# A change to a kernel

A Trainium2 kernel in raw Bass. Each change is traced through the code before it is run; then its result is given, and at the end why.

## The inputs

From the reference program:

~~~python
D_MODEL = 1024
BATCH = 1
SEQ = 256
DEPTH = 2
GRID_W = 64
CTX_LEN = 256
N_HEADS_A = 4
DH_A = 64
DV_A = 2 * DH_A
WIDTH_A = N_HEADS_A * DV_A
N_HEADS_B = 4
DK_B = 64
DV_B = 64
WIDTH_BK = N_HEADS_B * DK_B
WIDTH_B = N_HEADS_B * DV_B
FN_GROUPS = 4
FN_GROUP_DIM = 64
WIDTH_C = FN_GROUPS * FN_GROUP_DIM
MIX_WIDTH = WIDTH_A + WIDTH_B + WIDTH_C
PROJ_SIZES = (WIDTH_A, WIDTH_A, WIDTH_A, WIDTH_BK, WIDTH_BK, WIDTH_BK, WIDTH_B, WIDTH_B, WIDTH_C)
PROJ_WIDTH = 3 * WIDTH_A + 3 * WIDTH_BK + 2 * WIDTH_B + WIDTH_C
D_FF = 2816
CONV_W = 3
Q_BLOCK = 128
CHUNK = 64
ROPE_BASE = 10000.0
EPS = 1e-6
N_MIXERS = 2
CONV_EXPAND = 2
CONV_WIDTH = D_MODEL * CONV_EXPAND
CONV_K = 3
HEAD_DIM = 64
HEADS_PER_GROUP = D_MODEL // HEAD_DIM
DILATED_GROUPS = ((128, 1), (512, 4), (2048, 16))
N_GROUPS = len(DILATED_GROUPS)
ATTN_WIDTH = HEADS_PER_GROUP * HEAD_DIM
QKV_COLS = N_GROUPS * 3 * ATTN_WIDTH
BLOCK = 128
N_BUCKETS = 32
MAX_DISTANCE = 2048
N_CONV_LAYERS = (DEPTH + 1) // 2
def setup_inputs(seed=0):
    out = dict(first_inputs(seed))
    for name, value in second_inputs(seed + 1).items():
        if name != "x":
            out[name + "_2"] = value
    return out
def setup_inputs(seed=0):
    import zlib
    import numpy as np
    out = dict(_drawn_inputs(seed))
    spreads = {}
    factors = {'lam_qk': 4.407,
     'subln_w': 3.04,
     'hgrn_norm_w': 6.316,
     'conv_b': 4.745,
     'attn_norm_2': 2.802,
     'attn_q_gain_2': 6.793,
     'attn_k_gain_2': 6.529}
    for name, (base, spread) in spreads.items():
        noise = np.random.default_rng([zlib.crc32(name.encode()), seed]).standard_normal(out[name].shape)
        drawn = base * np.exp(spread * noise) if base else spread * noise
        out[name] = __import__('jax').numpy.asarray(drawn.astype(out[name].dtype))
    for name, factor in factors.items():
        out[name] = (out[name] * factor).astype(out[name].dtype)
    return out
~~~

## The kernel

This version passes the check below. Parts that the changes do not touch are left out, as marked.

~~~python
import math
from contextlib import ExitStack
import numpy as np
import concourse.bass as bass
from concourse import mybir
F32 = mybir.dt.float32
F32R = mybir.dt.float32r
U8 = mybir.dt.uint8
ALU = mybir.AluOpType
ACT = mybir.ActivationFunctionType
AX = mybir.AxisListType
P = 128
DM = 1024
KT = DM // P
# ... lines 15 to 77 left out
def constants():
# ... lines 79 to 92 left out
    means = np.kron(two, np.ones((64, 64))).astype(np.float32)
    wide = np.concatenate([ident, ident[::-1], sel.reshape(P, -1), means, dft_seq, dft_cos, dft_sin, rotate_matrix(), cos, sin,
# ... lines 95 to 101 left out
    for g, dil in enumerate((1, 4, 16)):
# ... lines 103 to 105 left out
class Signal:
    def __init__(self, sem, keys):
        self.sem = sem
        self.count = {k: i + 1 for i, k in enumerate(keys)}
    def after(self, key):
        return self.count[key]
# ... lines 112 to 117 left out
def program(nc, A, wide_c, mask_c, hot_c, tab_c, out):
# ... lines 119 to 121 left out
    def sem(name):
        return ctx.enter_context(nc.semaphore(name))
    with ctx:
# ... lines 125 to 149 left out
        HH = ht_hi[:, :].rearrange("p (k n) -> p k n", k=KT)
        HL = ht_lo[:, :].rearrange("p (k n) -> p k n", k=KT)
# ... lines 152 to 180 left out
        means = part(wide, 128)
# ... lines 182 to 189 left out
        BIAS = [*(bias_old[:, b, :, :] for b in range(2)),
                *(ht_b[:, b:b + 768].rearrange("p (g n) -> p g n", g=NG) for b in (0, 768))]
        NBIAS = len(BIAS)
        MASK = masks[:, :].rearrange("p (l n) -> p l n", l=MASKS)
        pos = [0]
        def sm(n):
            return part(small, n, pos)
        ssq, rstd, EPS_COL = sm(4), sm(4), sm(1)
        modt = sm(128).rearrange("p (l m k s) -> p l m k s", l=2, m=4, k=KT)
        nscale = sm(16).rearrange("p (k s) -> p k s", k=KT)
        hw = sm(128).rearrange("p (l n) -> p l n", l=2)
        lam2 = sm(4).rearrange("p (l a) -> p l a", l=2)
        neglam = sm(2)
        amax = sm(4).rearrange("p (b c) -> p b c", b=2)
        asum = sm(4).rearrange("p (b c) -> p b c", b=2)
        arec = sm(6).rearrange("p (b c) -> p b c", b=3)
        ossq, orstd = sm(2), sm(2)
        hssq, hrstd = sm(16).rearrange("p (t h) -> p t h", t=4), sm(16).rearrange("p (t h) -> p t h", t=4)
        minus_half = sm(4)
        bred, bmax, bsum, brec = sm(3), sm(3), sm(3), sm(3)
        rows = scr[:, 0:640].rearrange("p (c n) -> p c n", c=5)
        lam_rows = scr[:, 640:1152].rearrange("p (l a n) -> p l a n", l=2, a=4)
        lam_tmp = scr[:, 1152:1216]
        lb_rows = scr[:, 2048:3072].rearrange("p (l n) -> p l n", l=2)
        XE = [scr[:, 0:2048].rearrange("p (q l n) -> p q l n", q=2, l=8),
              ht_r[:, 0:2048].rearrange("p (q l n) -> p q l n", q=2, l=8)]
        KTT = scr[:, 2048:2560].rearrange("p (b q n) -> p b q n", b=2, q=2)
        ACC = scr[:, 2560:3584].rearrange("p (d a h n) -> p d a h n", d=2, a=2, h=2)
        ST = [scr[:, 3584:3840].rearrange("p (q n) -> p q n", q=2), ht_r[:, 3592:3848].rearrange("p (q n) -> p q n", q=2)]
        SE = ht_r[:, 2048:2568].rearrange("p (b n) -> p b n", b=2)
        KD = ht_r[:, 2568:3080].rearrange("p (b n) -> p b n", b=2)
        rope_t = mg[:, 2048:2560].rearrange("p (b n) -> p b n", b=2)
        FS = mg[:, 0:1024].rearrange("p (f n) -> p f n", f=2)
        YT4 = mg[:, 1024:1536].rearrange("p (f n) -> p f n", f=2)
        wf = scr[:, 3072:3584].rearrange("p (f n) -> p f n", f=2)
        E2 = ht_b[:, 2048:4096].rearrange("p (b c n) -> p b c n", b=2, c=2)
        AT = arena[:, 6144:7168].rearrange("p (b n) -> p b n", b=2)
        ON = ht_r[:, 3080:3336].rearrange("p (b n) -> p b n", b=2)
        o_squares = ht_r[:, 3336:3592].rearrange("p (b n) -> p b n", b=2)
        wo_t = scr[:, 0:1024].rearrange("p (b n) -> p b n", b=2)
        START_HOME = [*(arena[:, SLOT * n:SLOT * (n + 1)] for n in range(6)), ht_b[:, 0:SLOT], ht_b[:, SLOT:2 * SLOT]]
        EXTRA = {(0, 18): 4, (0, 19): 8}
        extra_home = arena[:, 2 * SLOT:3 * SLOT]
        extra_rows = mg[:, 3072:3584].rearrange("p (b n) -> p b n", b=2)
        start_rows = ht_r[:, 0:2048].rearrange("p (b n) -> p b n", b=8)
        grow = mg[:, 3584:4096].rearrange("p (b n) -> p b n", b=2)
        cond = cond_t[:, 0:2 * KT].rearrange("p (k s) -> p k s", k=KT)
        n_t = scr[:, 1024:2048].rearrange("p (b n) -> p b n", b=2)
# ... lines 238 to 243 stand in the diff
        Y2 = ht_r[:, 0:2048].rearrange("p (t n) -> p t n", t=2)
        YT2 = mg[:, 0:2048].rearrange("p (k n) -> p k n", k=KT)
        hot = res[0:32 + NG, 0:384]
        tabx = res[0:32 + NG, 384:384 + NG * NH]
        vec = res[0:NG * NH, 512:512 + 384]
        vec_d = nc.dram_tensor("bias_rows", [NG * NH, 384], F32, kind="Internal").ap()
        slot_in = [sem(f"slot_in{i}") for i in range(SLOTS)]
        slot_part = sem("slot_read_part_way")
        read_at, parts_read = [], [0]
        full = sem("psum_full")
        taken = [sem(f"psum_taken{i}") for i in range(BANKS)]
        s_in, s_const = sem("residual_in"), sem("constants_in")
        extra_in = sem("extra_conditioning_weights_in")
        s_cond, s_scan_in, s_mask_in = sem("conditioning_in"), sem("scan_in"), sem("masks_in")
        start_in = [sem(f"start_weights_in{i}") for i in range(8)]
        s_first = sem("first_constants_in")
        s_scan = sem("scan_ready")
        s_small, s_eps, s_mask = sem("small_in"), sem("eps_ready"), sem("masks_ready")
        s_half = sem("minus_half_ready")
        s_lb = sem("bounds_in")
        s_wf = sem("fnet_in")
        s_gb = sem("gate_bias_in")
        s_fw = sem("final_weight_in")
        s_vec = sem("bias_rows_out")
        s_hot = sem("hot_in")
        s_bias = [sem(f"bias_in{i}") for i in range(NBIAS)]
        s_out = sem("result_out")
        vector_step, scalar_step, pool_step = sem("vector_step"), sem("scalar_step"), sem("pool_step")
        def S(name, keys):
            return Signal(sem(name), keys)
        NORMS = [("n1", 0), ("n2", 0), ("n1", 1), ("n2", 1), ("fn", 0), ("cn", 0), ("an", 0)]
        BEFORE = {("n2", 0): ("w_out", 0), ("n1", 1): ("w_down", 0), ("n2", 1): ("w_out", 1),
                  ("fn", 0): ("w_down", 1), ("cn", 0): ("final", 0)}
        def norm_tiles(N):
            return range(NT) if N in (("n1", 0), ("n2", 0), ("n1", 1)) else range(2, NT)
        nk = [(N, t) for N in NORMS for t in norm_tiles(N)]
        squared = S("row_squares", nk)
        row_scale = S("row_scale", nk)
        scaled = S("scaled", [k for k in nk if k[0] != ("fn", 0)])
        res_new = S("residual_new", [(*st, t) for st, first in ((("w_out", 0), 0), (("w_down", 0), 0), (("w_out", 1), 2), (("w_down", 1), 2), (("final", 0), 2))
                                     for t in range(first, NT)])
        c_ready, first_scale = sem("conditioning_padding_ready"), sem("first_norm_scale_ready")
        lam_sum, lam_exp = sem("lam_sum"), sem("lam_exp")
        lb_abs, lb_exp = sem("lb_difference"), sem("lb_logs")
        gate_keys = [(li, t) for li in range(DEPTH) for t in range(NT)]
        z_read = S("z_read", gate_keys)
        z_soft = S("z_softplus", range(DEPTH))
        b_gap = S("bound_gap", [1])
        b_soft = S("bound_softplus", [1])
        g_ready = S("g_ready", range(DEPTH))
        part_keys = [(li, part_) for li in range(DEPTH) for part_ in range(2)]
        g_high = S("g_high", part_keys)
        g_split = S("g_split", part_keys)
        k_ready = S("k_ready", part_keys)
        GATE_PARTS = (slice(0, 1), slice(1, NT))
        def gate_part_of(t):
            return min(t, 1)
        def units(li):
            out_ = []
            for f, b in ((0, 1), (1, 0), (2, 3), (3, 2)):
                out_ += [(0, f), (1, b)]
            return out_
        HGRN_STEPS = 20
        UN = [(li, i) for li in range(DEPTH) for i in range(8)]
        def is_full(li, i):
            return li == 0 or i >= 4
        z_ready = S("z_ready", [u for u in UN if is_full(*u)])
        kd_ready = S("kd_ready", [u for u in UN if u[1] < 6])
        rec_keys = [(li, t) for li in range(DEPTH) for t in (range(NT) if li == 0 else range(2, NT))]
        rec_sum = S("rec_sum", rec_keys)
        og_exp = S("og_exp", rec_keys)
        rec_ready = S("rec_ready", rec_keys)
        def att_units(li):
            return [(t, h) for t in (range(NT) if li == 0 else range(2, NT)) for h in range(NH_A)]
        AU = [(li, u) for li in range(DEPTH) for u in range(len(att_units(li)))]
        a_max = S("a_max", AU)
        a_exp = S("a_exp", AU)
        a_ready = S("a_ready", AU)
        o_sq = S("o_squared", AU)
        o_rs = S("o_scale", AU)
        o_done = S("o_scaled", AU)
        FK = [(li, f) for li in range(DEPTH) for f in range(FT)]
        f_mid = S("ff_centre", [(li, 2 * f2 + j, a) for li in range(DEPTH) for f2 in range(FT // 2) for a in range(2) for j in range(2)])
        f_exp = S("ff_silu", FK)
        f_out = S("ff_product", FK)
        CK = list(range(ET))
# ... lines 330 to 335 stand in the diff
        BU = [(2 * i + j, t) for i in range(NH // 2) for t in range(2) for j in range(2)]
        b_max = S("b_max", BU)
        b_exp = S("b_exp", BU)
        CONV_J = [(e, j) for e in range(ET // 2) for j in range(2)]
        col_loads = []
        ncol = [0]
        def column(rows_ap, n, halves=False):
            c0 = ncol[0]
            ncol[0] += n
            done = 0
            while done < n:
                c, r = divmod(c0 + done, P)
                m = min(n - done, P - r)
                col_loads.append((rows_ap[done:done + m, :], c, r, m, halves))
                done += m
            return c0
        def as_rows(ap):
            return ap.rearrange("(r n) -> r n", n=P)
        col = {"c": column(as_rows(A["c"].rearrange("a n -> (a n)")), 8), "cc": column(as_rows(A["c_ctx"]), 8)}
        for li in range(DEPTH):
            col["b_ada", li] = column(as_rows(A["b_ada"][li, :]), 48)
            col["n1", li] = column(as_rows(A["norm1_w"][li, :]), 8)
            col["n2", li] = column(as_rows(A["norm2_w"][li, :]), 8)
            col["subln", li] = column(A["subln_w"][li:li + 1, :], 1)
            for j in range(3):
                col["cw", li, j] = column(as_rows(A["conv_w"][li, j, :]), 2 * FT)
            col["cb", li] = column(as_rows(A["conv_b"][li, :]), 2 * FT)
        col["cn", 0] = column(as_rows(A["conv_norm_2"][0, :]), 8)
        col["an", 0] = column(as_rows(A["attn_norm_2"][0, :]), 8)
        for j in range(3):
            col["cw2", j] = column(as_rows(A["conv_w_2"][0, j, :]), ET)
        col["gain", 0] = column(A["attn_q_gain_2"][0, :, :], NG, True)
        col["gain", 1] = column(A["attn_k_gain_2"][0, :, :], NG, True)
        NCOL = ncol[0]
        assert NCOL <= 568
        small_ins = [(lam_rows.rearrange("p l a n -> p (l a n)"), A["lam_qk"].rearrange("l a n -> (l a n)").partition_broadcast(P)),
                     (hw.rearrange("p l n -> p (l n)"), A["hgrn_norm_w"].rearrange("l n -> (l n)").partition_broadcast(P))]
        cond_ins = [(rows[r:r + m, c, :], src) for src, c, r, m, _ in col_loads[0:2]]
        assert [(c, r, m) for _, c, r, m, _ in col_loads[0:2]] == [(0, 0, 8), (0, 8, 8)]
        for src, c, r, m, halves in col_loads[2:]:
            if halves:
                small_ins += [(rows[r:r + m, c, 0:64], src), (rows[r:r + m, c, 64:128], src)]
            else:
                small_ins.append((rows[r:r + m, c, :], src))
        def pcol(key, j=0):
# ... lines 381 to 398 left out
        def spread(stage, lj):
            slots, _ = FILL[stage]
            return slots[slots.index(lj) - 1:slots.index(lj)] if lj != slots[0] else []
# ... lines 402 to 417 left out
        for li in range(DEPTH):
            W = A["w_in"][li, :, :]
            for n, (name, h, c0) in enumerate(W_IN):
# ... lines 421 to 458 left out
        item = {key: n for n, (key, _) in enumerate(plan)}
        split_keys = [key for key in item if key[0] != "ada"]
        nth_split = {item[key]: m for m, key in enumerate(split_keys)}
# ... lines 462 to 480 left out
        def bank(key, n=512):
# ... lines 482 to 524 left out
        def _(pe):
# ... lines 526 to 595 left out
            def t_out(key, w, m, cs, c0=0, open_=True, close_=True, normed=None):
                o = open_group(key) if open_ else ps[:, group[key] % BANKS, :]
                wh, wl = halves(w, KT)
                for k in range(KT):
                    if normed is not None:
                        pe.wait_ge(ht_done.sem, ht_done.after((normed, k)))
                    last = product(o[:, c0:c0 + cs.stop - cs.start], (wh[:, k, m * P:(m + 1) * P], wl[:, k, m * P:(m + 1) * P]),
                                   (HH[:, k, cs], HL[:, k, cs]), k == 0, k == KT - 1)
                if close_:
                    last.then_inc(full, 1)
            def first_out(keys, w, cs, normed):
                outs = [open_group(key) for key in keys]
                wh, wl = halves(w, KT)
                for k in range(KT):
                    pe.wait_ge(ht_done.sem, ht_done.after((normed, k)))
                    for m, o in enumerate(outs):
                        last = product(o[:, 0:cs.stop - cs.start], (wh[:, k, m * P:(m + 1) * P], wl[:, k, m * P:(m + 1) * P]),
                                       (HH[:, k, cs], HL[:, k, cs]), k == 0, k == KT - 1)
                        if k == KT - 1:
                            last.then_inc(full, 1)
            def tok_out(key_of, name, tiles, n_of, c_of=cols_of):
                outs = {}
                for h in range(2):
                    wh, wl = halves(weights((*name, h)), 4)
                    for t in tiles:
# ... lines 621 to 623 left out
                        for k in range(4):
                            last = product(outs[t][:, 0:n], (HH[:, 4 * h + k, c_of(t)], HL[:, 4 * h + k, c_of(t)]),
# ... lines 626 to 630 left out
            def w_in(li):
# ... lines 632 to 634 left out
                def after():
                    for lj in fill(("w_in", li), n):
                        ada(*lj)
                        for before in spread(("w_in", li), lj):
                            ada_spread(*before)
                    for lj in last_spread(("w_in", li), n):
                        ada_spread(*lj)
                    for no, (lj, at_) in enumerate(EXTRA.items()):
                        if li == 0 and n == at_:
                            pe.wait_ge(extra_in, 16 * (no + 1))
                            quadrants(("ada", *lj), extra_home)
                        if li == 0 and n == at_ + 1:
                            ada_spread(*lj)
# ... lines 648 to 667 left out
                for t in live:
                    o = open_group(("uf", li, t))
                    for k in range(KT):
                        last = product(o[:, 0:256], (HH[:, k, cols_of(t)], HL[:, k, cols_of(t)]), (wh[:, k, :], wl[:, k, :]),
# ... lines 672 to 725 left out
            def hgrn(li):
# ... lines 727 to 751 left out
                def scores(i):
                    d, t = un[i]
                    b = i % 2
                    if is_full(li, i):
# ... lines 756 to 760 left out
                        for lp in (3, 0, 1, 2):
                            outs = [open_group(("S", li, i, lp, par)) for par in range(2)]
                            for lv in range(2):
                                level = 2 * lp + lv
                                for p in range(2):
                                    c = (lv * 2 + p) * P
                                    for par, o in enumerate(outs):
# ... lines 768 to 775 left out
                def states(i):
                    d, t = un[i]
                    b = i % 2
                    if is_full(li, i):
# ... lines 780 to 784 left out
                        for p in range(2):
                            for par, o in enumerate(outs):
# ... lines 787 to 791 left out
                            if i >= 2:
                                for par, o in enumerate(outs):
# ... lines 794 to 876 left out
            def rows_twice(name, live, c_of):
                for c in range(2):
                    outs = [open_group((*name, c, t)) for t in live]
                    for h in range(2):
                        wh, wl = halves(weights((*name, c, h)), 4)
                        for t, o in zip(live, outs):
                            for k in range(4):
                                if c == 0 and t == live[0] and k % 2 == 0:
                                    pe.wait_ge(part_lo.sem, part_lo.after(((*name, 0, 4 * h), k)))
                                last = product(o[:, :], (HH[:, 4 * h + k, c_of(t)], HL[:, 4 * h + k, c_of(t)]),
# ... lines 887 to 890 left out
            def rows_out(name, parts, live, c_of, total):
                for c in range(2):
                    outs = [open_group((*name, c, t)) for t in live]
                    for r0, nrow in parts:
                        key = (*name, c, r0)
                        wh, wl = halves(weights(key), 4)
                        b = 4 * (FS_KEYS.index(key) % 2)
                        for t, o in zip(live, outs):
                            for k in range(nrow):
# ... lines 900 to 902 left out
                                last = product(o[:, :], (HH[:, b + k, c_of(t)], HL[:, b + k, c_of(t)]),
# ... lines 904 to 926 left out
                rows_out(("w_down", li), DOWN, live, cols_of, FT)
            pe.wait_ge(s_first, 16)
            pe.wait_ge(s_cond, 32)
            o = open_group("cond")
            pe.transpose(o[:, 0:16], rows[0:16, 0, :], ident[0:16, 0:16]).then_inc(full, 1)
            pe.wait_ge(c_ready, 1)
            pe.wait_ge(*taken_after("cond"))
            for n in range(8):
                pe.wait_ge(start_in[n], 16)
                quadrants(("ada", 0, n), START_HOME[n])
                if n == 2:
                    pe.wait_ge(s_small, 16 * len(small_ins))
                    for c in range((NCOL + P - 1) // P):
                        m = min(P, NCOL - c * P)
                        o = open_group(("cols", c))
                        pe.transpose(o[:, 0:m], rows[0:m, c, :], ident[0:m, 0:m]).then_inc(full, 1)
                if n == 3:
                    ada_spread(0, 0)
                    ada_spread(0, 1)
                if n >= 3:
                    ada_spread(0, n - 1)
            ada_spread(0, 7)
            for li in range(DEPTH):
                norm(("n1", li))
                w_in(li)
                weave(hgrn(li), attention(li), mixer_steps(li), (), True)
                merge_rec(li)
                w_out(li)
                ffn(li)
            norm(("cn", 0))
            for e in range(ET // 2):
                for q in C_IN:
                    w = weights(("c_in", e, q))
                    if (e, q) == (0, C_IN[0]):
                        first_out([("c", j, q) for j in range(2)], w, slice(256, 512), ("cn", 0))
                    else:
                        for j in range(2):
                            t_out(("c", 2 * e + j, q), w, j, slice(256, 512))
                    release()
            o = open_group("vec")
            pe.wait_ge(s_hot, 48)
            pe.matmul(o[0:NG * NH, 0:384], tabx, hot, start=True, stop=True).then_inc(full, 1)
            rows_out(("c_out",), C_OUT, (2, 3), lambda t: slice(t * P, (t + 1) * P), ET)
# ... lines 970 to 978 stand in the diff
                    t_out(("qk", key), w, 0, slice(256, 512), close_=False, normed=("an", 0) if key == (0, 0, 0) else None)
                    t_out(("qk", key), w, 1, slice(256, 512), 256, open_=False)
                    release()
                    pend.append(key)
                    if len(pend) > 1:
                        mean_of(pend.pop(0))
                for c in range(2):
                    outs = [open_group(("v2", g, c, t), closes_next=False) for t in range(2)]
                    for h in range(2):
                        wh, wl = halves(weights(("a_in", g, 2, 2 * c + h)), 4)
                        for t, o in enumerate(outs):
                            cs = slice(256 + t * P, 256 + (t + 1) * P)
                            for k in range(4):
                                last = product(o[:, :], (HH[:, 4 * h + k, cs], HL[:, 4 * h + k, cs]), (wh[:, k, :], wl[:, k, :]),
                                               h == 0 and k == 0, h == 1 and k == 3)
                            if h == 1:
                                last.then_inc(full, closed(("v2", g, c, t)))
                        release(last if h == 0 else None)
                        if pend:
                            mean_of(pend.pop(0))
            for j in range(4):
                w = weights(("a_in", "z", 0, j))
                t_out(("z2", j), w, 0, slice(256, 512), close_=False)
                t_out(("z2", j), w, 1, slice(256, 512), 256, open_=False)
                release()
            pe.wait_ge(q_done.sem, q_done.after(QKEYS[-1]))
            for g in range(NG):
                for c in range(2):
                    for t in range(2):
                        pe.wait_ge(*taken_after(("v2", g, c, t)))
            U = len(BU)
            for st in range(U + 3):
                if st < U and st % 2 == 0:
                    t = BU[st][1]
                    n = (t + 1) * P
                    for part_, gs in enumerate(((0, 1), (2,))):
                        outs = [open_group(("s2", u, part_)) for u in (st, st + 1)]
                        for g in gs:
                            for u, o in zip((st, st + 1), outs):
                                h = BU[u][0]
                                r = slice(64 * (h % 2), 64 * (h % 2) + 64)
                                last = pe.matmul(o[:, g % 2 * 256:g % 2 * 256 + n], QK2[r, g, 0, h // 2, cols_of(t)],
                                                 QK2[r, g, 1, h // 2, 0:n], start=True, stop=True)
                                if g == gs[-1]:
                                    last.then_inc(full, 1)
                if 0 <= st - 2 < U:
# ... lines 1025 to 1027 left out
                    for part_, gs in enumerate(((0, 1), (2,))):
# ... lines 1029 to 1034 left out
                if 0 <= st - 3 < U:
# ... lines 1036 to 1041 left out
                    for j, (g, kt) in enumerate(blocks):
# ... lines 1043 to 1056 left out
        def _(sp):
# ... lines 1058 to 1074 left out
            for n, (key, src) in enumerate(plan):
# ... lines 1076 to 1097 left out
        def _(pool):
# ... lines 1099 to 1110 left out
                for t in (range(NT) if li == 0 else range(2, NT)):
                    pool.wait_ge(rec_sum.sem, rec_sum.after((li, t)))
                    root(hrstd[:, t, :], hssq[:, t, :]).then_inc(og_exp.sem, 1)
                for _ in range(4):
                    yield
            def att_roots(li):
                U = len(att_units(li))
                for st in range(U + 3):
                    u = st - 2
                    if not 0 <= u < U:
                        yield
                        continue
                    pool.wait_ge(o_sq.sem, o_sq.after((li, u)))
                    b = slice(u % 2, u % 2 + 1)
                    root(orstd[:, b], ossq[:, b], P).then_inc(o_rs.sem, 1)
                    yield
            def gate_bias(li, g):
                row = A["b_ada"][li, (2 + 3 * g) * DM:(3 + 3 * g) * DM]
                for s in range(2 if li == 0 else 1):
                    pool.dma_start(GB[:, s, :], row.partition_broadcast(P)).then_inc(s_gb, 16)
            pool.memset(minus_half, -0.5).then_inc(s_half, 1)
            pool.wait_ge(s_half, 1)
            pow_norm(("n1", 0))
            pool.wait_ge(full, full_after((("n1", 0), KT - 1)))
            gate_bias(0, 0)
            pool.dma_start(wf, A["w_fnet"][0, :, :].rearrange("(f p) n -> p f n", p=P)).then_inc(s_wf, 16)
            for li in range(DEPTH):
                weave(hgrn_roots(li), att_roots(li), mixer_steps(li))
                pow_norm(("n2", li))
                pool.wait_ge(res_new.sem, res_new.after(("w_out", li, NT - 1)))
                gate_bias(li, 1)
                if li == 0:
                    pow_norm(("n1", 1))
                    pool.wait_ge(res_new.sem, res_new.after(("w_down", li, NT - 1)))
                    gate_bias(1, 0)
                    pool.dma_start(lb_rows, A["lb_param"].rearrange("l d n -> l (d n)").partition_broadcast(P)).then_inc(s_lb, 16)
                    pool.dma_start(wf, A["w_fnet"][1, :, :].rearrange("(f p) n -> p f n", p=P)).then_inc(s_wf, 16)
            pool.dma_start(GB[:, 1, :], A["final_norm_w"].partition_broadcast(P)).then_inc(s_fw, 16)
            pool.dma_start(hot, hot_c).then_inc(s_hot, 16)
            pool.dma_start(tabx[0:32, :], A["rel_bias_2"]).then_inc(s_hot, 16)
            pool.dma_start(tabx[32:32 + NG, :], tab_c).then_inc(s_hot, 16)
            pow_norm(("fn", 0))
            pow_norm(("cn", 0))
            pool.wait_ge(*taken_after("vec"))
# ... lines 1155 to 1161 stand in the diff
                    pool.wait_ge(full, full_after(("z2", 3)))
                src = bass.AP(tensor=vec_d.tensor, offset=h * 384, ap=[[1, P], [NH * 384, NG], [1, 256]])
                pool.dma_start(BIAS[h % NBIAS], src).then_inc(s_bias[h % NBIAS], 16)
            for b in range(NBIAS):
                pool.wait_ge(s_bias[b], 16 * len(range(b, NH, NBIAS)))
        @block.scalar
        def _(act):
            line = Line()
            for dst, src in small_ins[1::2]:
                act.dma_start(dst, src).then_inc(s_small, 16)
            act.wait_ge(s_eps, 1)
            act.wait_ge(full, full_after("cond"))
            act.activation(cond.rearrange("p k s -> p s k"), bank("cond", 16).rearrange("p (s k) -> p s k", s=2),
                           ACT.Silu).then_inc(taken_of("cond"), 1)
            def evict(key, dst, n):
                act.wait_ge(full, full_after(key))
                act.activation(dst, bank(key, n), ACT.Copy).then_inc(taken_of(key), 1)
            next_slot = [0]
            def split_next():
                m = next_slot[0]
                if m == len(split_keys):
                    return
                next_slot[0] += 1
                n = item[split_keys[m]]
                used = plan[n][1].shape[1] * plan[n][1].shape[2]
                act.wait_ge(slot_in[n % SLOTS], 16 * (n // SLOTS + 1))
                if m >= HIGH:
                    act.wait_ge(*read_at[item[split_keys[m - HIGH]]])
                act.activation(hi_slot(n)[:, 0:used], slot(n)[:, 0:used], ACT.Copy).then_inc(hi_in.sem, 1)
            def split_to(last):
                while next_slot[0] < len(split_keys) and item[split_keys[next_slot[0]]] <= last:
                    split_next()
            def squares(N, tiles=None):
                for t in norm_tiles(N) if tiles is None else tiles:
                    if N == ("n1", 0):
                        if t == 0:
                            act.wait_ge(s_in, 32)
                    elif N == ("an", 0):
                        act.wait_ge(*taken_after(("c_out", 0, t)))
                        act.wait_ge(*taken_after(("c_out", 1, t)))
                    else:
                        act.wait_ge(res_new.sem, res_new.after((*BEFORE[N], t)))
                    act.activation(XS[:, t, :], RES[:, t, :], ACT.Square, scale=1.0 / 32.0,
                                   accum_out=ssq[:, t:t + 1]).then_inc(squared.sem, 1)
            def norm(N):
# ... lines 1207 to 1212 left out
                for k in range(KT):
# ... lines 1214 to 1224 left out
                    else:
                        act.activation(v[:, 256:512], x[:, 256:512], ACT.Copy, scale=pcol(N, k)).then_inc(taken_of((N, k)), 1)
                split_to(first_item(N) + SLOTS - 1)
            def ada(li, n):
                key = ("ada", li, n)
                act.wait_ge(full, full_after(key))
                act.activation(row_of(li, n), bank(key, 256), ACT.Copy).then_inc(taken_of(key), 1)
            def w_in(li):
# ... lines 1233 to 1240 left out
                for n, (name, h, _) in enumerate(W_IN):
                    if name in ("qa", "ka"):
                        X, l0 = (QA, lo) if name == "qa" else (KA, 0)
                        for m in range(2):
                            key = (name, li, 2 * h + m)
                            act.wait_ge(full, full_after(key))
                            act.activation(X[:, 2 * h + m, l0:512], bank(key, 512 - l0), ACT.Copy,
# ... lines 1248 to 1258 left out
                    elif name == "ihgh" and h:
                        if li == 0:
                            act.wait_ge(s_scan_in, 16)
                            act.activation(scan_r[:, :], scan[:, :], ACT.Copy).then_inc(s_scan, 1)
                        for t in range(NT):
# ... lines 1264 to 1267 left out
                            act.activation(IH[:, t, :], bank(key)[:, 0:256], ACT.Copy).then_inc(taken_of(key), 1)
# ... lines 1269 to 1310 left out
            def gate_high(li, part_):
                ts = GATE_PARTS[part_]
                act.activation(gate_part(li, 0)[:, ts, :], GL[:, ts, :], ACT.Copy).then_inc(g_high.sem, 1)
# ... lines 1314 to 1319 left out
            def fnet_rows(li, s):
                key = ("f3", li, s)
                act.wait_ge(full, full_after(key))
                act.activation(MT[:, 6:8, s * 256:(s + 1) * 256],
                               bank(key).rearrange("p (c n) -> p c n", c=2), ACT.Copy).then_inc(taken_of(key), 1)
            def hgrn(li):
# ... lines 1326 to 1343 left out
                def large_blocks(i):
# ... lines 1345 to 1355 left out
                    for lo, hi in pairs:
                        first = group[keys[lo]] % BANKS
                        src = ps[:, first:first + hi - lo, :]
                        for r, c, c0 in blocks:
                            ins = act.activation(ACC[r, d, lo:hi, :, c],
                                                 src[r, :, c0:c0 + 256].rearrange("p a (h n) -> p a h n", h=2)[:, :, :, c], ACT.Copy)
# ... lines 1362 to 1380 left out
            def merge_rec(li):
                for p in range(2):
# ... lines 1383 to 1385 left out
                    act.activation(MT[:, 4 + p, lo:512], bank(key)[:, lo:512], ACT.Copy).then_inc(taken_of(key), 1)
                act.wait_ge(*taken_after(("rec", li, 1)))
            def attention(li):
# ... lines 1389 to 1391 left out
                for st in range(U + 3):
# ... lines 1393 to 1412 left out
                    if 0 <= st - 2 < U:
# ... lines 1414 to 1422 left out
                        act.activation(ON[:, u % 2, :], bank(("av", li, u), P), ACT.Copy, scale=arec[:, u % 3, 0:1]).then_inc(taken_of(("av", li, u)), 1)
                    if 0 <= st - 3 < U:
# ... lines 1425 to 1427 left out
                        act.activation(MT[:, h, cols_of(t)], bank(("oT", li, u), P), ACT.Copy,
                                                           scale=pcol(("subln", li))).then_inc(taken_of(("oT", li, u)), 1)
                    yield
            def split_rows(X, key, n, r0, nrow, lo, last_read=None):
# ... lines 1432 to 1434 left out
                elif n >= 2:
                    act.wait_ge(*read_at[item[FS_KEYS[FS_KEYS.index(key) - 2]]])
                for k in range(0, nrow, 2):
                    act.activation(HH[:, b + k:b + k + 2, lo:lo + X.shape[2]], X[:, r0 + k:r0 + k + 2, :], ACT.Copy).then_inc(part_hi.sem, 1)
# ... lines 1439 to 1473 left out
                ada(0, n)
                if n == 2:
                    for c in range((NCOL + P - 1) // P):
                        m = min(P, NCOL - c * P)
                        evict(("cols", c), cols[:, c * P:c * P + m], m)
                    act.wait_ge(lam_sum, 2 * DEPTH)
                    act.activation(lam2, lam2, ACT.Exp).then_inc(lam_exp, 1)
                if 3 <= n < 7:
                    squares(("n1", 0), [n - 3])
            split_to(0)
            for li in range(DEPTH):
                norm(("n1", li))
                w_in(li)
                weave(hgrn(li), attention(li), mixer_steps(li))
                merge_rec(li)
                act.wait_ge(*taken_after(("oT", li, len(att_units(li)) - 1)))
                for n, r0 in enumerate((0, 4)):
                    lo = 0 if li == 0 else 256
                    split_rows(MT[:, :, lo:512], ("w_out", li, 0, r0), n, r0, 4, lo)
                act.wait_ge(full, full_after(("E", li, 7, 1, 1)))
                for n in range(4):
                    split_next()
                ffn(li)
            norm(("fn", 0))
            norm(("cn", 0))
            for e2 in range(ET // 2):
                for q in C_IN:
                    for j in range(2):
                        e = 2 * e2 + j
                        key = ("c", e, q)
                        if q in (1, 3):
                            act.wait_ge(full, full_after(key))
                        if q == 1:
                            if e >= 2:
                                act.wait_ge(c_out.sem, c_out.after(e - 2))
                            act.activation(CC[:, j, 0, :], bank(key, 256), ACT.Copy).then_inc(taken_of(key), 1)
                        if q == 3:
                            act.activation(CC[:, j, 1, :], bank(key, 256), ACT.Silu).then_inc(taken_of(key), 1)
                    if (e2, q) != (ET // 2 - 1, C_IN[-1]):
                        split_next()
            for n, (c, (r0, nrow)) in enumerate([(c, part) for c in range(2) for part in C_OUT]):
                act.wait_ge(c_out.sem, c_out.after(r0 + nrow - 1))
                split_rows(YC, ("c_out", c, r0), n, r0, nrow, 256, ("c", ET - 1, 0))
# ... lines 1517 to 1522 stand in the diff
                    n = QKEYS.index(key)
                    act.wait_ge(full, full_after(("ms", key)))
                    if n >= 4:
                        act.wait_ge(q_done.sem, q_done.after(QKEYS[n - 4]))
                    act.activation(RQ[:, n % 4, :], bank(("ms", key)), ACT.Ln, bias=EPS_COL).then_inc(taken_of(("ms", key)), 1)
                for key in four:
                    n = QKEYS.index(key)
                    act.wait_ge(*taken_after(("ms", key)))
                    act.activation(RQ[:, n % 4, :], RQ[:, n % 4, :], ACT.Exp, scale=-0.5).then_inc(q_rs.sem, 1)
            for g, a, j in A_IN:
                if g == "z":
                    key = ("z2", j)
                    act.wait_ge(full, full_after(key))
                    act.wait_ge(s_vec, 16)
                    act.activation(ZS[:, 2 * j:2 * j + 2, :], bank(key).rearrange("p (m n) -> p m n", m=2),
                                   ACT.Silu).then_inc(taken_of(key), 1)
                elif a < 2:
                    key = (g, a, j)
                    n = QKEYS.index(key)
                    act.wait_ge(full, full_after(("qk", key)))
# ... lines 1543 to 1548 stand in the diff
                        pend = pend[4:]
                elif j == 0 and pend:
                    scales_of(pend)
                    pend = []
                elif j % 2:
                    for t in range(2):
                        evict(("v2", g, j // 2, t), V2[:, g, t, j // 2 * 512:(j // 2 + 1) * 512], 512)
                if (g, j) != ("z", 3):
                    split_next()
            for st in range(len(BU) + 2):
                if st < len(BU):
                    u = st
                    h, t = BU[u]
                    n = (t + 1) * P
                    act.wait_ge(b_max.sem, b_max.after(BU[u]))
                    act.activation(LG[:, u % 3, :, 0:n], LG[:, u % 3, :, 0:n], ACT.Exp,
                                                     bias=bmax[:, u % 3:u % 3 + 1], accum_out=bsum[:, u % 3:u % 3 + 1]).then_inc(b_exp.sem, 1)
                if 0 <= st - 2:
                    u = st - 2
                    h, t = BU[u]
                    n = (t + 1) * P
                    key = ("eT", u, 0)
                    act.wait_ge(full, full_after(key))
                    if u >= 2:
                        act.wait_ge(full, full_after(("o2", u - 2)))
                    act.activation(E3[:, u % 2, 0:512].rearrange("p (g n) -> p g n", g=2)[:, :, 0:n],
                                             bank(key).rearrange("p (g n) -> p g n", g=2)[:, :, 0:n], ACT.Copy).then_inc(taken_of(key), 1)
                    evict(("eT", u, 1), E3[:, u % 2, 512:512 + n], n)
            for n, r0 in enumerate((0, 4)):
                act.wait_ge(*taken_after(("yT", KT - 1)))
                split_rows(YT2, ("a_out", 0, r0), n, r0, 4, 256)
            for n in range(2):
                split_next()
        @block.vector
        def _(dve):
            line = Line()
            next_slot = [0]
            def split_next():
                m = next_slot[0]
                if m == len(split_keys):
                    return
                next_slot[0] += 1
                n = item[split_keys[m]]
                used = plan[n][1].shape[1] * plan[n][1].shape[2]
                dve.wait_ge(hi_in.sem, hi_in.after(split_keys[m]))
                dve.tensor_tensor(slot(n, ring_lo)[:, 0:used], slot(n)[:, 0:used], hi_slot(n)[:, 0:used], ALU.subtract).then_inc(lo_in.sem, 1)
# ... lines 1595 to 1606 left out
            def norm(N):
# ... lines 1608 to 1623 left out
                for k in range(KT):
                    v = n_t[:, k % 2, lo:512]
                    dve.wait_ge(*taken_after((N, k)))
                    dve.tensor_copy(HH[:, k, lo:512], v).then_inc(vector_step, line.one())
                    dve.wait_ge(vector_step, line.n)
                    dve.tensor_tensor(HL[:, k, lo:512], v, HH[:, k, lo:512], ALU.subtract).then_inc(ht_done.sem, 1)
# ... lines 1630 to 1651 left out
            def w_in(li):
                if li:
                    dve.wait_ge(s_lb, 16)
                    dve.tensor_tensor(lb_rows[:, 0, :], lb_rows[:, 1, :], lb_rows[:, 0, :], ALU.subtract).then_inc(lb_abs, 1)
                    dve.wait_ge(lb_exp, 1)
                    dve.scalar_tensor_tensor(lb_rows[:, 1, :], lb_rows[:, 0, :], 0.0, lb_rows[:, 1, :], ALU.min,
                                             ALU.subtract).then_inc(vector_step, line.one())
                    dve.wait_ge(vector_step, line.n)
                    dve.tensor_tensor(lb_rows[:, 0, :], lb_rows[:, 1, :], lb_rows[:, 0, :], ALU.subtract).then_inc(vector_step, line.one())
                    dve.wait_ge(vector_step, line.n)
                for n, (name, h, _) in enumerate(W_IN):
# ... lines 1663 to 1694 left out
            def gate_logs(li):
# ... lines 1696 to 1699 left out
                if li == 0:
                    dve.wait_ge(vector_step, line.n)
                    dve.tensor_tensor(GL, GL, SP, ALU.subtract).then_inc(g_ready.sem, 1)
                    return
                lower, least = (lb_rows[:, j, :].unsqueeze(1).to_broadcast([P, NT, 512]) for j in range(2))
                dve.tensor_tensor(GL, GL, SP, ALU.subtract).then_inc(vector_step, line.one())
                dve.wait_ge(vector_step, line.n)
                dve.tensor_tensor(KRAW, KRAW, lower, ALU.subtract).then_inc(vector_step, line.one())
                dve.tensor_tensor(GL, GL, lower, ALU.add).then_inc(vector_step, line.one())
                dve.wait_ge(vector_step, line.n)
                dve.tensor_tensor(SP, GL, least, ALU.subtract).then_inc(b_gap.sem, 1)
# ... lines 1711 to 1713 left out
            def gate_low(li, part_):
                ts = GATE_PARTS[part_]
                dve.wait_ge(g_high.sem, g_high.after((li, part_)))
                dve.tensor_tensor(gate_part(li, 1)[:, ts, :], GL[:, ts, :], gate_part(li, 0)[:, ts, :], ALU.subtract).then_inc(g_split.sem, 1)
# ... lines 1718 to 1899 left out
            def add_out(name, live, c, gated, signal=None):
                for i, t in enumerate(live):
# ... lines 1902 to 1916 left out
            def split_rows(X, key, n, r0, nrow, lo):
                b = 4 * (n % 2)
                c = slice(lo, lo + X.shape[2])
                for k in range(0, nrow, 2):
                    dve.wait_ge(part_hi.sem, part_hi.after((key, k)))
                    dve.tensor_tensor(HL[:, b + k:b + k + 2, c], X[:, r0 + k:r0 + k + 2, :], HH[:, b + k:b + k + 2, c],
                                      ALU.subtract).then_inc(part_lo.sem, 1)
# ... lines 1924 to 1980 left out
            for li in range(DEPTH):
                dve.tensor_tensor(neglam[:, li:li + 1], lam2[:, li, 1:2], lam2[:, li, 0:1], ALU.subtract).then_inc(vector_step, line.one())
# ... lines 1983 to 1991 left out
            for li in range(DEPTH):
# ... lines 1993 to 1997 left out
                for n, r0 in enumerate((0, 4)):
# ... lines 1999 to 2032 left out
            for n, (c, (r0, nrow)) in enumerate([(c, part) for c in range(2) for part in C_OUT]):
# ... lines 2034 to 2048 left out
            def scale(four):
                for key in four:
                    r = RQ[:, QKEYS.index(key) % 4, :].rearrange("p (m n) -> p m n", m=4)
                    dve.wait_ge(q_rs.sem, q_rs.after(key))
                    dve.tensor_tensor(q_place(key), q_place(key), r, ALU.mult).then_inc(q_done.sem, 1)
            for g, a, j in A_IN:
                if g != "z" and a < 2:
                    key = (g, a, j)
                    dve.wait_ge(q_sq.sem, q_sq.after(key))
# ... lines 2058 to 2069 left out
            for st in range(len(BU) + 3):
                if st < len(BU):
# ... lines 2072 to 2075 left out
                    if t == 0:
                        dve.wait_ge(s_bias[h % NBIAS], 16 * (h // NBIAS + 1))
                    if u >= 3:
                        dve.wait_ge(full, full_after(("eT", u - 3, 1)))
                    for part_, gs in enumerate(((0, 1), (2,))):
# ... lines 2081 to 2084 left out
                        dve.scalar_tensor_tensor(LG[:, b, g0:g0 + ng, 0:n], src, 0.125,
                                                           BIAS[h % NBIAS][:, g0:g0 + ng, 256 - n:256], ALU.mult, ALU.add).then_inc(taken_of(key), 1)
# ... lines 2087 to 2108 left out
            for n, r0 in enumerate((0, 4)):
# ... lines 2110 to 2137 left out
~~~

## The check

Each version is built for the chip and then run in the instruction-level simulator with its race detector on. The run must end, and the outputs must be finite and agree with the reference within bounds. A version can fail by a data race, a semaphore race, a deadlock, NaN or inf, wrong values, a read of memory that it has not written, or a refusal by the build. The simulator fills memory that was never written with NaN and refuses most reads of bytes that still belong to an earlier tile.

## Change 1, to the kernel above

~~~diff
--- before.py
+++ after.py
@@ -238,6 +238,9 @@
         FC = scr[:, 0:3072].rearrange("p (b a n) -> p b a n", b=2, a=3)
         CC = scr[:, 0:2048].rearrange("p (b a n) -> p b a n", b=2, a=4)
         SQ = scr[:, 0:1024].rearrange("p (b n) -> p b n", b=2)
+        SQ_HI = [HH[:, 2 * b:2 * b + 2, 0:256] for b in range(2)]
+        SQ_LO = [HH[:, 4 + 2 * b:6 + 2 * b, 0:256] for b in range(2)]
+        means_r = HL[:, 7, 0:P]
         RQ = scr[:, 1024:3072].rearrange("p (b n) -> p b n", b=4)
         LG = scr[:, 0:2304].rearrange("p (b g n) -> p b g n", b=3, g=NG)
         E3 = scr[:, 2304:3840].rearrange("p (b n) -> p b n", b=2)
@@ -330,6 +333,9 @@
         c_out = S("conv_product", CK)
         QKEYS = [(g, a, j) for g in range(NG) for a in range(2) for j in range(4)]
         q_sq = S("qk_squared", QKEYS)
+        q_hi = S("qk_squares_high", QKEYS)
+        q_lo = S("qk_squares_split", QKEYS)
+        means_ready = sem("means_single_ready")
         q_rs = S("qk_scale", QKEYS)
         q_done = S("qk_scaled", QKEYS)
         zk = [(c, t) for c in range(2) for t in range(2)]
@@ -970,9 +976,12 @@
             norm(("an", 0))
             pend = []
             def mean_of(key):
-                pe.wait_ge(q_sq.sem, q_sq.after(key))
+                pe.wait_ge(means_ready, 1)
+                pe.wait_ge(q_lo.sem, q_lo.after(key))
                 o = open_group(("ms", key))
-                pe.matmul(o[:, :], means, SQ[:, QKEYS.index(key) % 2, :], start=True, stop=True).then_inc(full, 1)
+                b = QKEYS.index(key) % 2
+                pe.matmul(o[:, :], means_r, SQ_HI[b], start=True, stop=False)
+                pe.matmul(o[:, :], means_r, SQ_LO[b], start=False, stop=True).then_inc(full, 1)
             for g in range(NG):
                 for key in [(g, a, j) for a in range(2) for j in range(4)]:
                     w = weights(("a_in", *key))
@@ -1155,7 +1164,14 @@
             pool.dma_start(vec_d, vec).then_inc(s_vec, 16)
             pool.wait_ge(s_vec, 16)
             pow_norm(("an", 0))
+            def squares_low():
+                for n, key in enumerate(QKEYS):
+                    pool.wait_ge(q_hi.sem, q_hi.after(key))
+                    pool.tensor_tensor(SQ_LO[n % 2], SQ[:, n % 2, :].rearrange("p (m n) -> p m n", m=2), SQ_HI[n % 2],
+                                       ALU.subtract).then_inc(q_lo.sem, 1)
             for h in range(NH):
+                if h == NBIAS:
+                    squares_low()
                 if h >= NBIAS:
                     pool.wait_ge(b_max.sem, b_max.after((h - NBIAS, 1)))
                 elif h == 2:
@@ -1517,6 +1533,7 @@
                 if n:
                     split_next()
             norm(("an", 0))
+            act.activation(means_r, means, ACT.Copy).then_inc(means_ready, 1)
             pend = []
             def scales_of(four):
                 for key in four:
@@ -1543,6 +1560,8 @@
                     if n >= 2:
                         act.wait_ge(full, full_after(("ms", QKEYS[n - 2])))
                     act.activation(SQ[:, n % 2, :], bank(("qk", key)), ACT.Square, scale=0.125).then_inc(q_sq.sem, 1)
+                    act.wait_ge(q_sq.sem, q_sq.after(key))
+                    act.activation(SQ_HI[n % 2], SQ[:, n % 2, :].rearrange("p (m n) -> p m n", m=2), ACT.Copy).then_inc(q_hi.sem, 1)
                     pend.append(key)
                     if len(pend) == 5:
                         scales_of(pend[:4])
~~~

### Trace

1. The diff, in order.
 - Hunk 1 names `SQ_HI` (HH rows 0-1 and 2-3, columns 0:256), `SQ_LO` (HH rows 4-5 and 6-7, columns 0:256) and `means_r` (HL row 7, columns 0:128).
 - Hunk 2 adds signals `q_hi` and `q_lo` (24 keys each: 3 groups x 2 x 4) and semaphore `means_ready`.
 - Hunk 3 makes `mean_of` wait on `means_ready` and `q_lo`, and run two accumulating matmuls instead of one into bank `("ms", key)`.
 - Hunk 4 adds a Pool loop `squares_low()`, called inside the bias loop at `h == NBIAS`, which waits on `q_hi` and increments `q_lo`.
 - Hunk 5 adds an ACT copy of `means` to `means_r`, incrementing `means_ready`.
 - Hunk 6 adds an ACT wait on `q_sq` and an ACT copy to `SQ_HI`, incrementing `q_hi`.

2. Shapes of hunk 1. HH is `ht_hi` seen as p k n with 8 rows k; other code slices its columns to 512, so `HH[:, 2*b:2*b+2, 0:256]` is [128, 2, 256], 512 elements. `SQ[:, b, :]` is 512 wide and is rearranged to (2, 256), so the copy and the subtract agree elementwise. `means_r` is [128, 128], the width a stationary operand takes. The dtype lines of `ht_hi` and `ht_lo` are left out.

3. Are columns 0:256 of HH free here? The printed PE readers in this phase use `slice(256, 512)`, `256 + t * P`, or t in (2, 3) in `rows_out`, all at columns 256 and up. The norm's `HH[:, k, lo:512]` has its `lo` in a left-out line, but the ACT branch `v[:, 256:512]` points to 256 for `an`. No printed line of this phase reads or writes the left half under the name HH. Whether `ht_b` aliases this storage lies in left-out lines; step 8 returns to that.

4. `means_r` and its wait. ACT writes it after `norm(("an", 0))` with `.then_inc(means_ready, 1)`. PE waits `pe.wait_ge(means_ready, 1)` before each use, so the first read follows the write. ACT's path to that copy needs only the norm, which uses no signal of the change. This closes.

5. The ACT side of the split for n = 0. The Square into `SQ[:, 0, :]` increments `q_sq` to 1; `act.wait_ge(q_sq.sem, q_sq.after(key))` waits for 1; the copy then raises `q_hi` to 1. The wait serves the same-engine dependency through SBUF. For n = 2 the line `act.wait_ge(full, full_after(("ms", QKEYS[n - 2])))` precedes the Square. That ms group closes after both matmuls, and its `q_lo` wait shows that Pool had finished reading SQ slot 0. Reuse of SQ, SQ_HI and SQ_LO slots is therefore ordered, provided that Pool runs.

6. The PE side. For g = 0 the first key (0,0,0) is appended to `pend` after its `t_out` pair. After the second key, `len(pend) > 1` holds and `mean_of((0,0,0))` runs. It waits `q_lo.after((0,0,0))` = 1. PE issues in program order, so nothing after this wait starts until Pool has incremented `q_lo` once. After it come the rest of g = 0, then g = 1 and 2, and only then the loop `for j in range(4)` that opens `("z2", j)`.

7. Does Pool reach `squares_low` at that time? The only call is
 `if h == NBIAS: squares_low()`.
 `BIAS` is a list of two slices of `bias_old` and two of `ht_b`, so `NBIAS = len(BIAS)` = 4. The heads run over `NH`, where `HEADS_PER_GROUP` is 1024 // 64 = 16.
 - h = 0: neither branch applies (0 is below 4 and is not 2); the bias DMA into BIAS[0] is issued.
 - h = 1: likewise into BIAS[1].
 - h = 2: the call is skipped, since 2 is not 4; `elif h == 2:` takes the printed line `pool.wait_ge(full, full_after(("z2", 3)))`.
 - h = 3 and h = 4 come only after that wait, and only h = 4 would call `squares_low`.
 The wait at h = 2 stands on Pool's own queue, ahead of all 24 subtracts.

8. Can that wait be met without the subtracts? `full` is incremented in the printed lines by PE alone, as groups close. `full_after(("z2", 3))` is the count once the last z2 group has closed, and z2 comes after the whole g loop. PE has stopped at the `q_lo` wait for key (0,0,0), within g = 0. In the old code `mean_of` waited on `q_sq`, which ACT produced without Pool, so the h = 2 wait held up nothing that PE needed. That wait holds BIAS[2], in `ht_b`, back until the projections have been read, which suggests that `ht_b` shares storage with a projection buffer.

9. Is there another source of `q_lo`? The only `then_inc(q_lo.sem, 1)` is in `squares_low`. DVE's scale part waits on `q_rs`, which ACT gives after the ms bank. Neither touches `q_lo`. Could PE have closed z2 earlier? No: the z2 loop is written after the g loop, and MATMULs start in program order as the Trainium skill states for TensorE.

10. So the cycle is: PE waits `q_lo >= 1`; Pool gives it only after `full` reaches the z2,3 count; PE gives that only after passing the `q_lo` wait. ACT goes on for a while: key 0 and key 1 are squared and copied, and at n = 2 ACT waits for the ms of key 0, which never closes. DVE then starves for `q_rs` behind them. All engines stop.

11. Remaining places. The matmul pair uses `start=True, stop=False` and then `start=False, stop=True` in one bank with no other group between, so the accumulation is in order. The subtract on Pool reads SBUF only (SQ and HH), so the GpSimd ban on PSUM is not touched. The matmul's moving operand has two free dims against a flat 512-column output; both count 512, within the limit of one bank. The 3-D access pattern has its partitions in dim 0 only.

12. Pool before the loop: `pow_norm(("an", 0))` is needed by the norm that precedes the projections and needs nothing from the new signals, so Pool does reach h = 2 and stops there. No schedule avoids this, since each queue keeps the order of its own waits.

13. Weighing: the cycle between PE's first `mean_of` and Pool's h = 2 wait is certain and rests on printed lines. A possible overlap between `ht_b` bias loads and the new HH halves would come only after z2 and is never reached. No printed line shows an illegal operand. The forecast is a deadlock at the first `q_lo` wait.

Verdict before the run: it deadlocks (chance of passing: 3 in 100).

### Result

The version deadlocked.

~~~text
DeadlockException: Deadlock detected!
simulate(): machine quiescent with 6 timeline(s) still parked — deadlock:
  Core 0: PE waits for PL, PL waits for PE.
  Core 0: PE is stuck at I-9274 (EventSemaphore, just before kernel.py:983): qk_squares_split (Sem182) is 0 and must be >= 1. PL I-12514 (TensorTensor, kernel.py:1170) would add 1, but comes 2 instructions after I-12511, where PL is stuck; 23 more instructions would add to it.
  Core 0: PL is stuck at I-12511 (DMACopy, kernel.py:1180): psum_full (Sem104) is 747 and must be >= 809. PE I-9276 (Matmult, kernel.py:984) would add 1, but comes 2 instructions after I-9274, where PE is stuck; 233 more instructions would add to it.
  Core 0: ACT is stuck at I-14668 (EventSemaphore, just before kernel.py:1562): psum_full (Sem104) is 747 and must be >= 749. PE I-9276 (Matmult, kernel.py:984) would add 1, but comes 2 instructions after I-9274, where PE is stuck; 233 more instructions would add to it.
  Core 0: DVE is stuck at I-18263 (TensorScalarPtr, kernel.py:2077): qk_squared (Sem180) is 2 and must be >= 3. ACT I-14669 (Activation, kernel.py:1562) would add 1, but comes 1 instruction after I-14668, where ACT is stuck; 21 more instructions would add to it.
  Core 0: SP is stuck at I-12198 (DMACopy, kernel.py:1099): psum_full (Sem104) is 747 and must be >= 749. PE I-9276 (Matmult, kernel.py:984) would add 1, but comes 2 instructions after I-9274, where PE is stuck; 233 more instructions would add to it.
~~~

## Trying a fix

Steps 7 to 10 found this cycle: PE at I-9274 lacks `qk_squares_split` 1, and PL at I-12511 wants `psum_full` 809, which stands at 747. The repair must put `squares_low()` ahead of Pool's z2 wait; calling it at `h == 2` does so and keeps that wait.

~~~diff
--- before.py
+++ after.py
@@ -1171,5 +1171,5 @@
                                        ALU.subtract).then_inc(q_lo.sem, 1)
             for h in range(NH):
-                if h == NBIAS:
+                if h == 2:
                     squares_low()
                 if h >= NBIAS:
~~~

Pool now subtracts all 24 keys before waiting for ("z2", 3). Each subtract needs only `q_hi`, and ACT's wait for the mean two keys back stands on earlier subtracts, so the queues advance. All means close before z2, ahead of the `ht_b` loads. The remaining risk is left-out storage: the left halves of HH and `means_r` in HL may alias live data, or their dtype may not suit. That seems less likely than a pass. Chance of passing: 80 in 100.

The patched version passed the check.

The run confirms that Pool reaches the subtracts, that every group closes and that the outputs agree with the reference within bounds; the patched version was not run on a chip. The "must" of the try holds only while the subtracts stay on Pool's queue behind the same wait for z2. The patch cures the fault and keeps the whole change. It holds the bias loads from h = 2 on behind no further event, since the z2 count already stands behind all the means. A call ahead of the `for h in range(NH)` loop would serve too. The forecast's doubt about aliasing and dtype was a guess at left-out lines.

## Why change 1 failed

One queue keeps the order of its waits, so work that PE needs before z2 cannot stand behind Pool's wait for z2. The Trainium skill page on TensorE calls the Pool queue strict FIFO and says matmuls stay in program order, so a chip would hang too (not run). Before the change the h = 2 wait was harmless, since `mean_of` waited on `q_sq`, which ACT supplied.

The trace in hindsight. Steps 6 to 9 decided it.

Step 10 is false where it says "DVE then starves for `q_rs`": DVE is stuck on `qk_squared`, which is 2 and must be at least 3, because ACT stops before its third Square. Step 10 also names the wrong wait for ACT: ACT needs `psum_full` at 749, while the ms group of key 0 would bring it only to 748. The count of 749 is the close of key 2's own `("qk", key)` group, whose wait comes first in ACT's code and which PE would produce after that ms group.

Step 8's link between `ht_b` and a projection buffer, step 3's `lo` for the norm and step 12's need for `pow_norm` rested on left-out lines. The doubt of steps 3 and 13 about `ht_b` and the new HH halves is settled for the simulator: the patched version, with the same buffers, passed.

To carry over. When work that another engine now waits for is put into an existing queue, list the waits that already stand before it in that queue, and check that none needs an event which comes, directly or through further engines, only after that other engine's new wait.
